# A change to a kernel

A Trainium2 kernel in raw Bass. Each change is traced through the code before it is run; then its result is given, and at the end why.

## The inputs

From the reference program:

~~~python
D_MODEL = 1024
BATCH = 1
SEQ = 256
DEPTH = 2
D_MIX = D_MODEL
GROUP_W = D_MIX // 4
ROPE_THETA = 500000.0
NORM_EPS = 1e-6
Q_BLOCK = 128
NEG = -1e30
FORCE = 1e4
F32 = jnp.float32
MLA_HEADS = 4
MLA_NOPE = 64
MLA_ROPE = 32
MLA_V = GROUP_W // MLA_HEADS
MLA_Q_RANK = 192
MLA_KV_RANK = 128
NSA_HEADS = 4
NSA_HD = GROUP_W // NSA_HEADS
NSA_ROT = NSA_HD // 4
CMP_STRIDE = 16
CMP_LEN = 2 * CMP_STRIDE
SEL_LEN = 64
SEL_TOPN = 16
WINDOW = 512
LRU_W = GROUP_W
LRU_BLOCKS = 4
LRU_BW = LRU_W // LRU_BLOCKS
LRU_C = 8.0
CONV_W = 4
SSD_HEADS = 4
SSD_HD = GROUP_W // SSD_HEADS
SSD_GROUPS = 2
SSD_STATE = 128
SSD_CHUNK = 128
SSD_DI = SSD_HEADS * SSD_HD
SSD_XBC = SSD_DI + 2 * SSD_GROUPS * SSD_STATE
MLA_COLS = MLA_Q_RANK + MLA_KV_RANK + MLA_ROPE
NSA_COLS = NSA_HEADS * NSA_HD + 6 * NSA_HD + 3 * NSA_HEADS
LRU_COLS = 2 * LRU_W
SSD_COLS = SSD_DI + SSD_XBC + SSD_HEADS
IN_COLS = MLA_COLS + NSA_COLS + LRU_COLS + SSD_COLS
D_FF = 3584
N_EXPERTS = 8
TOP_K = 2
~~~

The reference program's inputs, by name, type and shape:

~~~text
x: float32 [1, 256, 1024]
positions: int32 [256]
norm_mix: float32 [2, 1024]
w_in: float32 [2, 1024, 2544]
mla_q_norm: float32 [2, 192]
mla_w_uq: float32 [2, 192, 384]
mla_kv_norm: float32 [2, 128]
mla_w_ukv: float32 [2, 128, 512]
nsa_cmp_pe: float32 [2, 2, 32, 64]
nsa_w_cmp: float32 [2, 2, 2048, 64]
lru_conv_w: float32 [2, 4, 256]
lru_conv_b: float32 [2, 256]
lru_w_gate: float32 [2, 2, 4, 64, 64]
lru_b_gate: float32 [2, 2, 256]
lru_lambda: float32 [2, 256]
ssd_conv_w: float32 [2, 4, 768]
ssd_conv_b: float32 [2, 768]
ssd_dt_bias: float32 [2, 4]
ssd_a_log: float32 [2, 4]
ssd_d: float32 [2, 4]
group_norm: float32 [2, 4, 256]
w_out: float32 [2, 1024, 1024]
norm_ffn: float32 [2, 1024]
ffn_w_gate: float32 [1, 1024, 3584]
ffn_w_up: float32 [1, 1024, 3584]
ffn_w_down: float32 [1, 3584, 1024]
moe_router: float32 [1, 1024, 8]
moe_w_gate: float32 [1, 8, 1024, 3584]
moe_w_up: float32 [1, 8, 1024, 3584]
moe_w_down: float32 [1, 8, 3584, 1024]
norm_final: float32 [1024]
~~~

## The kernel

This version passes the check below. Parts that the changes do not touch are left out, as marked.

~~~python
from contextlib import ExitStack
import numpy as np
import concourse.bass as bass
from concourse import mybir
F32 = mybir.dt.float32
F32R = mybir.dt.float32r
I32 = mybir.dt.int32
U32 = mybir.dt.uint32
BF16 = mybir.dt.bfloat16
ALU = mybir.AluOpType
ACT = mybir.ActivationFunctionType
AX = mybir.AxisListType
P = 128
# ... lines 14 to 18 left out
HD, NROT, NH = 64, 16, 4
CSTRIDE, CLEN = 16, 32
SSD_H, SSD_G = 4, 2
GW = 256
RING = 7
SLOT = 2048
FC = 512
SPLIT = 3
W_OUT_ORDER = (2, 0, 3, 1)
def trunk(nc, x, positions, norm_mix, w_in, mla_q_norm, mla_w_uq, mla_kv_norm, mla_w_ukv, nsa_cmp_pe,
# ... lines 29 to 32 left out
    S = x.shape[1]
    L = norm_mix.shape[0]
    TB = S // P
    KT = D // P
    FF = ffn_w_gate.shape[2]
    NCH = FF // FC
    FT = FC // P
    NE = moe_w_gate.shape[1]
    NC = S // CSTRIDE - 1
# ... lines 42 to 59 left out
    with ctx:
# ... lines 61 to 68 left out
        ones = sb("ones", [P, P])
# ... lines 70 to 73 left out
        kcT = sb("kcT", [P, NC])
        vc = sb("vc", [P, HD])
# ... lines 76 to 81 left out
        w_cmp = sb("w_cmp", [P, CLEN, HD])
        pe_row = sb("pe_row", [CLEN, L, P])
        pe_t = sb("pe_t", [P, L, CLEN])
# ... lines 85 to 104 left out
        flag = sb("flag", [P, 1])
# ... lines 106 to 120 left out
        xbc = work[:, 3 * (3 + S):9 * (3 + S)].rearrange("p (i t) -> p i t", i=6)[:, :, 0:S]
        yd = work[:, 0:TB * GW].rearrange("p (t c) -> p t c", t=TB)
        xraw = take(6, 3 + S)
# ... lines 124 to 158 left out
        cin = slot1[:, 0:CLEN * NC].rearrange("p (j n) -> p j n", j=CLEN)
        xtok, xdt, dec1 = (slot1[:, CLEN * NC + i * TB * GW:CLEN * NC + (i + 1) * TB * GW] for i in range(3))
        xtok, xdt = (v.rearrange("p (t c) -> p t c", t=TB) for v in (xtok, xdt))
# ... lines 162 to 186 left out
        oa = take(TB, GW)
# ... lines 188 to 196 left out
        lt1, lt2 = (hn[:, 1, i * 2 * S:(i + 1) * 2 * S].rearrange("p (i t) -> p i t", i=2) for i in range(2))
        lrstd = lt2[:, 0, :]
        la, ld, lb, lgate = (hT[:, 2 * i:2 * i + 2, :] for i in range(4))
# ... lines 200 to 247 left out
        for_act, act_took = sem("for_act"), sem("act_took")
        lam_args, lam_logs, half_b_ready = sem("lam_args"), sem("lam_logs"), sem("half_b_ready")
        rope_args, trig_ready = sem("rope_args"), sem("trig_ready")
        ms_ready, rstd_ready = sem("ms_ready"), sem("rstd_ready")
# ... lines 252 to 254 left out
        qk_roped, nsa_roped, cin_ready, gate_th = sem("qk_roped"), sem("nsa_roped"), sem("cin_ready"), sem("gate_th")
        cmp_ready, rows_ready, masked = sem("cmp_ready"), sem("rows_ready"), sem("masked")
        o_ready, yn_ready, yT_ready = sem("o_ready"), sem("yn_ready"), sem("yT_ready")
        lru_conv, ssd_conv = sem("lru_conv"), sem("ssd_conv")
        lru_vec, lru_act, ssd_vec, ssd_act = sem("lru_vec"), sem("lru_act"), sem("ssd_vec"), sem("ssd_act")
# ... lines 260 to 323 left out
        mark = {}
        block = ctx.enter_context(nc.Block())
        @block.tensor
        def _(pe):
            gave, given, used_banks = [0, 0], [0, 0], [0, 0]
# ... lines 329 to 332 left out
            def bank(pool):
                k = 4 * pool + used_banks[pool] % 4
                used_banks[pool] += 1
                claim(k)
                return banks[k]
# ... lines 338 to 342 left out
            def give(mm, who, b):
                given[who] += 1
                s = (for_dve, for_act)[who]
                mm.then_inc(s, 1)
                taken(who, b, s, given[who])
# ... lines 348 to 380 left out
            def ffn(n, base, x_hi, x_lo, u0, s0, more=None):
# ... lines 382 to 393 left out
                def down(c, h):
                    if h == 0:
                        pe.wait_ge(hidT_lo_ready, s0 + n * (c + 1))
                    last = c == NCH - 1 and h == 1
# ... lines 398 to 443 left out
            for l in range(L):
# ... lines 445 to 447 left out
                def by_token(p, n, between=None):
                    b = [bank(1), bank(1)]
                    for h in range(2):
                        if h == 1 and between is not None:
                            between()
                        for low in (False, True):
                            w = parts_of(p, p, h, low).rearrange("p (k n) -> p k n", k=4)
                            for tb in range(TB):
                                t = slice(tb * P, (tb + 1) * P)
                                for k in range(4):
                                    mm = products3(b[tb][:, 0:n], hT_hi[:, 4 * h + k, t], hT_lo[:, 4 * h + k, t],
                                                   w[:, k, 0:n], h == 0 and k == 0, h == 1 and k == 3, low)
                                if h == 1 and low and tb == 0:
# ... lines 461 to 467 stand in the diff
                            pe.wait_ge(hT_lo_ready, 8 * l + 2 * h + 2)
                        for low in (False, True):
                            w = parts_of(p, p, h, low).rearrange("p (k n) -> p k n", k=4)
                            for i in range(4):
                                o = b[i][:, 0:S]
                                for k in range(4):
                                    start, stop = h == 0 and k == 0, h == 1 and k == 3
                                    if z and i >= 2:
                                        t = slice((i - 2) * P, (i - 1) * P)
                                        mm = products3(o, hT_hi[:, 4 * h + k, t], hT_lo[:, 4 * h + k, t],
                                                       w[:, k, GW:2 * GW], start, stop, low)
                                        continue
                                    wk = w[:, k, i * P:(i + 1) * P]
                                    mm = pe.matmul(o, wk, hT_hi[:, 4 * h + k, :],
                                                   start=start and not low, stop=stop and low)
                                    if not low:
# ... lines 484 to 489 stand in the diff
                                given_by_unit(p + 2, who, b[3])
                            if after is not None and (h, low) in after:
                                after[h, low]()
                def turn_latents():
                    pe.wait_ge(cn_ready, l + 1)
                    b = bank(0)
# ... lines 496 to 499 left out
                    give(mm, 0, b)
                    b = bank(0)
# ... lines 502 to 540 left out
                def turn_qk():
                    pe.wait_ge(qk_roped, l + 1)
                    for src in (qtok, kcat):
                        for hp in range(2):
                            b = bank(0)
                            for i in range(2):
                                for tb in range(TB):
                                    mm = pe.transpose(b[0:QK, (2 * i + tb) * P:(2 * i + tb + 1) * P],
                                                      src[:, tb, 2 * hp + i, :], ident[:, :])
                            give(mm, 1, b)
                    mark["qk", l] = gave[1]
                def scores(n):
                    br, tb = AJ[n]
                    t0, t1 = tb * P, (tb + 1) * P
# ... lines 555 to 561 stand in the diff
                    for g in range(4 // per):
                        b = bank(0)
                        pe.matmul(b[:, 0:per * nk].rearrange("p (h k) -> p h k", h=per), ident_b[:, :], bias,
                                  start=True, stop=False)
                        for i in range(per):
                            h = g * per + i
                            q, k = {"mla": (qT[0:QK, h, t0:t1], kT[0:QK, h, 0:nk]),
                                    "cmp": (nqT[0:HD, h, t0:t1], kcT[0:HD, :]),
                                    "sel": (nqT[0:HD, h, t0:t1], ksT[0:HD, 0:nk]),
                                    "win": (nqT[0:HD, h, t0:t1], kwT[0:HD, 0:nk])}[br]
                            mm = pe.matmul(b[:, i * nk:(i + 1) * nk], q, k, start=False, stop=(i == per - 1))
                        give(mm, 1, b)
                    mark["scores", l, n] = gave[1]
                def turn_probs(n, pool=1):
                    br, tb = AJ[n]
                    pe.wait_ge(act_took, mark["scores", l, n])
                    nb = 1 if br == "cmp" else tb + 1
                    if br == "cmp":
                        pe.wait_ge(masked, 2 * l + tb + 1)
                    rows = NC if br == "cmp" else P
                    for g in range(nb):
                        b = bank(pool)
                        for i in range(4):
                            h, kb = divmod(4 * g + i, nb)
                            mm = pe.transpose(b[0:rows, i * P:(i + 1) * P],
                                              prob[:, n % 2, h, kb * P:kb * P + rows], ident[:, :])
                        give(mm, 1, b)
                    mark["probT", l, n] = gave[1]
# ... lines 590 to 596 stand in the diff
                    for h in range(4):
                        for kb in range(nb):
                            i = h * nb + kb
                            rows = NC if br == "cmp" else P
                            v = {"mla": vtok[:, kb, h, :], "cmp": vc[0:NC, :],
                                 "sel": utok[:, kb, KV0 + 3 * HD:KV0 + 4 * HD],
                                 "win": utok[:, kb, KV0 + 5 * HD:KV0 + 6 * HD]}[br]
                            mm = pe.matmul(b[:, h * HD:(h + 1) * HD], probT[0:rows, n % 2, i * P:(i + 1) * P], v,
# ... lines 605 to 624 stand in the diff
                    for g in range(2):
                        b = bank(1)
                        for i in range(2):
                            mm = pe.matmul(b[:, i * S:(i + 1) * S], lru_w[:, l, g, i, :], xb[:, i, :], start=True,
                                           stop=True)
                        give(mm, 1, b)
                    mark["lgate", l] = gave[1]
                def ssd_sums():
                    pe.wait_ge(ssd_act, 2 * l + 2)
                    b = bank(0)
                    for tb in range(TB):
                        for i in range(2):
                            mm = pe.transpose(b[:, tb * GW + i * P:tb * GW + (i + 1) * P],
                                              xbc[:, i, tb * P:(tb + 1) * P], ident[:, :])
                    give(mm, 0, b)
                    pe.wait_ge(ssd_vec, 4 * l + 2)
                    b = bank(0)
                    pe.matmul(b[:, 0:SSD_H], upper[:, :], dts[:, 5, 0, :], start=True, stop=True)
                    pe.matmul(b[:, SSD_H:2 * SSD_H], ones[:, :], dts[:, 5, 0, :], start=True, stop=False)
                    give(pe.matmul(b[:, SSD_H:2 * SSD_H], upper[:, :], dts[:, 5, 1, :], start=False, stop=True), 0, b)
                    for hp in range(2):
                        b = bank(1)
                        for i in range(2):
                            h = 2 * hp + i
                            da = [dts[:, 5, tb, h:h + 1].broadcast_to([P, P]) for tb in range(TB)]
                            pe.matmul(b[:, i * S:i * S + P], da[0], upper[:, :], start=True, stop=True)
                            pe.matmul(b[:, i * S + P:(i + 1) * S], da[0], ones[:, :], start=True, stop=False)
                            mm = pe.matmul(b[:, i * S + P:(i + 1) * S], da[1], upper[:, :], start=False, stop=True)
                        give(mm, 1, b)
                    mark["dec", l] = gave[1]
                def ssd_cb():
                    for sb_ in range(TB):
                        b = bank(0)
                        n = S - sb_ * P
                        for g in range(SSD_G):
                            mm = pe.matmul(b[:, g * n:(g + 1) * n], xbc[:, 2 + g, sb_ * P:(sb_ + 1) * P],
                                           xbc[:, 4 + g, sb_ * P:S], start=True, stop=True)
                        give(mm, 0, b)
# ... lines 663 to 673 left out
                def lru_square():
                    pe.wait_ge(lru_act, 5 * l + 4)
                    b = bank(0)
                    for i in range(2):
                        mm = pe.matmul(b[:, 0:S], ones[:, :], lt1[:, i, :], start=(i == 0), stop=(i == 1))
                    give(mm, 0, b)
# ... lines 680 to 688 left out
                def project_output(i):
# ... lines 690 to 693 left out
                    last = i == 3
                    order = [(tb, low) for tb in range(TB) for low in (False, True)] if last else \
                        [(tb, low) for low in (False, True) for tb in range(TB)]
                    for tb, low in order:
                        w = parts_of(p, p, i, low).rearrange("p (k n) -> p k n", k=2)
                        for half in range(2):
                            for k in range(2):
                                kk, t = 2 * W_OUT_ORDER[i] + k, slice(tb * P, (tb + 1) * P)
                                mm = products3(banks[4 + 2 * tb + half][:, :], yT_hi[:, kk, t], yT_lo[:, kk, t],
                                               w[:, k, half * 512:(half + 1) * 512], i == 0 and k == 0,
                                               last and k == 1, low)
                        if last and low and tb == 0:
                            mm.then_inc(proj_done, 1)
                    mm.then_inc(units_used, 1)
                by_channel(p, 0, 0, first=True)
                by_token(p + 2, UA)
                mark["ua", l] = gave[1]
                lru_gates()
                by_token(p + 4, UB + SSD_H, between=turn_latents)
# ... lines 713 to 737 stand in the diff
                        project_output(0)
                products(6)
                turn_probs(7, 0)
                turn_output(2)
# ... lines 742 to 747 left out
                pe.wait_ge(act_took, gave[1])
                pe.wait_ge(dve_took, gave[0])
# ... lines 750 to 831 left out
        def _(sp):
# ... lines 833 to 850 left out
            def first_loads(l, wg, wu, wd):
                for at in range(3):
                    wait_free(BASE_FFN[l] + at)
                    if at == 0:
                        sp.wait_ge(dve_took, mark["pv", l, 1])
                    if at == 1:
                        sp.wait_ge(ssd_vec, 4 * l + 4)
                    if at == 2:
                        sp.wait_ge(act_took, mark["probT", l, len(AJ) - 1])
                        out_load(l, 3)
                        sp.wait_ge(dve_took, mark["pv", l, len(AJ) - 1])
# ... lines 862 to 865 left out
            def ffn_load(wg, wu, wd, at, p):
                (w, c), h = FFN_ORDER[at // 2], at % 2
                if w == "down":
                    r0 = c * FC + h * 256
                    dst, src = slot_r(p), wd[r0:r0 + 256, :]
                else:
                    dst = slot_k(p)
                    src = (wg if w == "gate" else wu)[h * 512:(h + 1) * 512, c * FC:(c + 1) * FC]
                sp.dma_start(dst, src.rearrange("(k p) n -> p k n", p=P)).then_inc(slot_full[p % RING], 16)
# ... lines 875 to 883 left out
            def rows(name, src, n, cols=P):
                r0 = PR[name]
                sp.dma_start(prow[r0:r0 + n, :, 0:cols], src).then_inc(prow_in, 16)
# ... lines 887 to 925 left out
        def _(pool):
            chain = [0]
            def link(ins):
                chain[0] += 1
                ins.then_inc(pool_chain, 1)
                pool.wait_ge(pool_chain, chain[0])
            pool.dma_start(pos_i[:, :], positions.rearrange("(t p) -> p t", p=P),
                           allow_slow_non_contiguous=True).then_inc(pos_in, 16)
            def mixer_weights(l):
                pool.dma_start(w_uq[:, :, :], mla_w_uq[l].rearrange("(i p) n -> p i n", p=96)).then_inc(mixw_in, 16)
                pool.dma_start(w_ukv[:, :], mla_w_ukv[l]).then_inc(mixw_in, 16)
                for i in range(2):
                    pool.dma_start(w_cmp[i * HD:(i + 1) * HD, :, :],
                                   nsa_w_cmp[l, i].rearrange("(j d) e -> d j e", d=HD)).then_inc(mixw_in, 16)
# ... lines 940 to 965 left out
            def roots(c0, n):
# ... lines 967 to 969 left out
                pool.tensor_tensor(rstd[:, c0:c0 + n], stat[:, c0:c0 + n], minus_half[:, 0:n], ALU.pow)\
                    .then_inc(rstd_ready, 1)
            for l in range(L):
# ... lines 973 to 975 left out
                if l == 0:
                    for i, src in enumerate((ssd_dt_bias, ssd_a_log, ssd_d)):
                        pool.dma_start(ssd_par[:, :, i, :], src[:, :].partition_broadcast(P)).then_inc(misc_in, 16)
# ... lines 979 to 985 left out
                if l == 0:
# ... lines 987 to 990 left out
                    pool.wait_ge(*filled_by[0][mark["cmp", 0] - 1][:2])
# ... lines 992 to 1024 left out
        def _(act):
            chain = [0]
            took = [0]
            def link(ins):
                chain[0] += 1
                ins.then_inc(act_chain, 1)
                act.wait_ge(act_chain, chain[0])
            def filled():
                s, value, b = filled_by[1][took[0]]
                act.wait_ge(s, value)
                took[0] += 1
                return b
# ... lines 1037 to 1045 left out
            def split(p, dmas=1, n=512):
                fills[p % RING] += 16 * dmas
                act.wait_ge(slot_full[p % RING], fills[p % RING])
                if p >= SPLIT:
                    act.wait_ge(units_used, used_before(p))
                dst = w_hi[:, split_slot(p), :].rearrange("p (k n) -> p k n", k=4)
                act.activation(dst[:, :, 0:n], slot_k(p)[:, :, 0:n], ACT.Copy).then_inc(hi_ready, 1)
            def split_input(norm):
                for g in range(4):
                    act.wait_ge(dve_took, mark["turned", norm, g])
# ... lines 1056 to 1059 left out
                def split(at):
                    i = (base + at) % RING
                    landed[i] += 16
                    if at < ahead:
                        return
                    act.wait_ge(slot_full[i], fill0 + (filled0[i] + landed[i]))
                    act.wait_ge(units_used, u0 + (at - SPLIT + 1))
                    act.activation(w_hi[:, (base + at) % SPLIT, :], ring[:, i, :], ACT.Copy).then_inc(hi_ready, 1)
# ... lines 1068 to 1091 left out
            for l in range(L):
# ... lines 1093 to 1100 left out
                if l == 0:
                    for tb in range(TB):
                        act.wait_ge(rstd_ready, tb + 1)
# ... lines 1104 to 1120 left out
                def keep_tokens(unit, n):
                    for tb in range(TB):
                        b = filled()
                        act.activation(utok[:, tb, unit * UA:unit * UA + n], b[:, 0:n], ACT.Copy)\
                            .then_inc(act_took, 1)
                    act.wait_ge(act_took, took[0])
# ... lines 1127 to 1133 left out
                for g in range(2):
# ... lines 1135 to 1138 left out
                    e.then_inc(act_took, 1)
                act.wait_ge(lru_vec, 5 * l + 1)
                act.activation(lgate[:, :, :], lgate[:, :, :], ACT.Tanh, scale=float(np.sqrt(2 / np.pi)))\
                    .then_inc(lru_act, 1)
                split(p + 6)
                act.wait_ge(lru_vec, 5 * l + 2)
                act.activation(lt2[:, :, :], la[:, :, :], ACT.Tanh, scale=0.5)
                act.activation(ld[:, :, :], la[:, :, :], ACT.Exp).then_inc(lru_act, 1)
# ... lines 1147 to 1154 left out
                for tb in range(TB):
# ... lines 1156 to 1158 left out
                    act.activation(qtok[:, tb, :, :], b[:, 0:MLA_H * QK].rearrange("p (h d) -> p h d", h=MLA_H),
                                   ACT.Copy).then_inc(act_took, 1)
                    v = filled()[:, :].rearrange("p (h d) -> p h d", h=MLA_H)
                    act.activation(kcat[:, tb, :, 0:NOPE], v[:, :, 0:NOPE], ACT.Copy)
                    act.activation(vtok[:, tb, :, :], v[:, :, NOPE:], ACT.Copy).then_inc(act_took, 1)
# ... lines 1164 to 1167 left out
                for hp in range(2):
                    b = filled()
                    act.activation(nqT[0:HD, 2 * hp:2 * hp + 2, :],
                                   b[0:HD, :].rearrange("p (h t) -> p h t", h=2), ACT.Copy, scale=HD ** -0.5)\
                        .then_inc(act_took, 1)
                b = filled()
                act.activation(kvcT[:, :], b[:, 0:S], ACT.Copy)
                act.activation(ksT[0:HD, :], b[0:HD, S:2 * S], ACT.Copy).then_inc(act_took, 1)
                b = filled()
                act.activation(kwT[0:HD, :], b[0:HD, 0:S], ACT.Copy).then_inc(act_took, 1)
                for i in range(4):
                    b = filled()
                    act.activation(xraw[:, i, 3:3 + S], b[:, 0:S], ACT.Copy).then_inc(act_took, 1)
                act.wait_ge(lru_vec, 5 * l + 3)
                act.activation(lb[:, :, :], lb[:, :, :], ACT.Sqrt).then_inc(lru_act, 1)
                for dst, scale in ((qT, QK ** -0.5), (kT, 1.0)):
                    for hp in range(2):
                        b = filled()
                        act.activation(dst[0:QK, 2 * hp:2 * hp + 2, :],
                                       b[0:QK, :].rearrange("p (h t) -> p h t", h=2), ACT.Copy, scale=scale)\
                            .then_inc(act_took, 1)
                def exps(n):
# ... lines 1190 to 1193 left out
                    for g in range(4 // per):
# ... lines 1195 to 1199 left out
                        e.then_inc(act_took, 1)
                def turned_probs(n):
# ... lines 1202 to 1204 left out
                    if n >= 2:
                        act.wait_ge(*filled_by[0][mark["pv", l, n - 2] - 1][:2])
                    rows = NC if br == "cmp" else P
                    for i in range(1 if br == "cmp" else tb + 1):
                        b = filled()
                        act.activation(probT[0:rows, n % 2, i * 512:(i + 1) * 512], b[0:rows, :], ACT.Copy)\
                            .then_inc(act_took, 1)
                def split_output(i):
                    q = W_OUT_ORDER[i]
                    if q == 2:
                        act.wait_ge(yT_ready, l + 1)
                    else:
                        act.wait_ge(dve_took, mark["yT", l, 2 if q == 3 else q])
                    act.activation(yT_hi[:, 2 * q:2 * q + 2, :], yT[:, 2 * q:2 * q + 2, :], ACT.Copy)\
                        .then_inc(yT_hi_ready, 1)
                exps(0)
                for i in range(2):
                    b = filled()
                    act.activation(xraw[:, 4 + i, 3:3 + S], b[:, 0:S], ACT.Copy).then_inc(act_took, 1)
# ... lines 1224 to 1243 stand in the diff
                            for i in range(2):
                                h = 2 * hp + i
                                act.activation(dec0[:, h, :], b[:, i * S:(i + 1) * S], ACT.Exp,
                                               bias=nacs[:, 0, h:h + 1])
# ... lines 1248 to 1266 stand in the diff
                act.wait_ge(o_ready, l + 1)
                for tb in range(TB):
                    mean_square(5 * l + 3, 2 + tb, ob[:, tb, :], GW, junk[:, 0, :])
                split(p + 13)
                split_output(3)
# ... lines 1272 to 1286 left out
            def weighted_output(u0, jobs_before):
                act.wait_ge(units_used, u0)
                act.wait_ge(to_ready, jobs_before + 1)
                for half in range(2):
                    act.activation(ysb[:, half * 512:(half + 1) * 512], banks[4 + half][:, :], ACT.Copy,
                                   scale=slot_w[:, 0:1]).then_inc(y_ready, 1)
# ... lines 1293 to 1322 left out
        def _(dve):
            chain = [0]
            took = [0]
            def link(ins):
                chain[0] += 1
                ins.then_inc(dve_chain, 1)
                dve.wait_ge(dve_chain, chain[0])
            counts = {}
            def signal(ins, name, s):
                counts[name] = counts.get(name, TB if name == "hn" else 0) + 1
                ins.then_inc(s, 1)
                dve.wait_ge(s, counts[name])
            def filled():
                s, value, b = filled_by[0][took[0]]
                dve.wait_ge(s, value)
                took[0] += 1
                return b
            def take_bank(ins):
                ins.then_inc(dve_took, 1)
                dve.wait_ge(dve_took, took[0])
# ... lines 1343 to 1348 left out
            def rope_start():
# ... lines 1350 to 1358 left out
                for i in range(2):
# ... lines 1360 to 1362 left out
                    src = ang
                    for part in PARTS:
# ... lines 1365 to 1367 left out
                        src = rr
# ... lines 1369 to 1380 left out
            def normed(l2, turn_set):
                for tb in range(TB if l2 else 0):
                    dve.wait_ge(rstd_ready, 8 * (l2 // 2) + 6 * (l2 % 2) + tb + 1)
# ... lines 1384 to 1408 left out
            def split(p, n=512):
                dve.wait_ge(hi_ready, p + 1)
                hi = w_hi[:, split_slot(p), :].bitcast(F32).rearrange("p (k n) -> p k n", k=4)
                dst = w_lo[:, split_slot(p), :].rearrange("p (k n) -> p k n", k=4)
                dve.tensor_tensor(dst[:, :, 0:n], slot_k(p)[:, :, 0:n], hi[:, :, 0:n], ALU.subtract)\
                    .then_inc(lo_ready, 1)
            def add_sums(tb):
                for half in range(2):
                    r = xres[:, tb, half * 512:(half + 1) * 512]
                    ins = dve.tensor_tensor(r, r, banks[4 + 2 * tb + half][:, :], ALU.add)
# ... lines 1419 to 1423 left out
                def split(at):
                    if at < ahead:
                        return
                    dve.wait_ge(hi_ready, u0 + (at + 1))
                    v = (base + at) % SPLIT
                    dve.tensor_tensor(w_lo[:, v, :], ring[:, (base + at) % RING, :], w_hi[:, v, :].bitcast(F32),
                                      ALU.subtract).then_inc(lo_ready, 1)
# ... lines 1431 to 1463 left out
            for l in range(L):
# ... lines 1465 to 1493 left out
                def conv(dst, raw, w, bias_, n, lo, hi):
                    for i in range(lo, hi):
                        link(dve.tensor_scalar(dst[:, i, :], raw[:, i, 0:S], pcol(l, w, i), pcol(l, bias_, i),
                                               ALU.mult, ALU.add))
                        for t in range(1, 4):
                            ins = dve.scalar_tensor_tensor(out=dst[:, i, :], in0=raw[:, i, t:t + S],
                                                           scalar=pcol(l, w, n * t + i), in1=dst[:, i, :],
                                                           op0=ALU.mult, op1=ALU.add)
                            if not (t == 3 and i == hi - 1):
                                link(ins)
                    return ins
# ... lines 1505 to 1518 left out
                signal(dve.tensor_tensor(lgate[:, :, :], lgate[:, :, :], g, ALU.mult), "lru_vec", lru_vec)
                split(p + 5, UB + SSD_H)
                dve.wait_ge(act_took, mark["ua", l])
                dve.wait_ge(rstd_ready, 8 * l + 3)
# ... lines 1523 to 1532 left out
                dve.wait_ge(act_took, mark["lgate", l])
# ... lines 1534 to 1549 left out
                dve.wait_ge(act_took, mark["u", l])
# ... lines 1551 to 1560 left out
                dve.wait_ge(lru_act, 5 * l + 2)
# ... lines 1562 to 1564 left out
                link(dve.tensor_scalar(lt2[:, :, :], lb[:, :, :], -0.5, 1.0, ALU.mult, ALU.add))
                signal(dve.scalar_tensor_tensor(out=lb[:, :, :], in0=lb[:, :, :], scalar=0.0,
                                                in1=ld[:, :, :], op0=ALU.max, op1=ALU.mult),
                       "lru_vec", lru_vec)
                split(p + 8)
                link(dve.scalar_tensor_tensor(out=lt1[:, :, :], in0=lth[:, 2:4, :], scalar=1.0, in1=xb[:, :, :],
                                              op0=ALU.add, op1=ALU.mult))
                dve.wait_ge(act_took, mark["qkv", l])
                sh = [P, TB, MLA_H, ROPE // 2]
                v = qtok[:, :, :, NOPE:QK]
                link(rope((v[:, :, :, 0:16], v[:, :, :, 16:32]), trig[:, 1, :, :].unsqueeze(2).broadcast_to(sh),
                          trig[:, 0, :, :].unsqueeze(2).broadcast_to(sh), sh))
# ... lines 1577 to 1586 stand in the diff
                    per = 4 if br == "cmp" else 512 // nk
                    gs = 4 // per
                    for g in range(gs):
                        s_, v_, b = filled_by[1][mark["scores", l, n] - gs + g]
# ... lines 1591 to 1595 left out
                def mask_cmp(n):
                    tb = AJ[n][1]
                    dve.wait_ge(act_took, mark["scores", l, n])
# ... lines 1599 to 1601 left out
                def outputs(n):
                    br, tb = AJ[n]
                    dve.wait_ge(act_took, mark["scores", l, n])
# ... lines 1605 to 1614 left out
                    if br in ("win", "cmp"):
                        ins = dve.tensor_tensor(ob[:, tb, :], ob[:, tb, :], ot[:, :], ALU.add)
# ... lines 1617 to 1620 left out
                def scaled(i, src, c0):
                    for tb in range(TB):
                        ins = dve.tensor_scalar(yn[:, i, tb, :], src[:, tb, :], rstd[:, c0 + tb:c0 + tb + 1], None,
                                                ALU.mult)
                        if tb == 0:
                            link(ins)
                        else:
                            signal(ins, "yn", yn_ready)
                def turned_output(grp):
                    b = filled()
                    gain = par[:, l, PR["grp"] + 2 * grp:PR["grp"] + 2 * grp + 2].unsqueeze(2)\
                        .broadcast_to([P, 2, S])
                    take_bank(dve.tensor_tensor(yT[:, 2 * grp:2 * grp + 2, :],
                                                b[:, :].rearrange("p (k t) -> p k t", k=2), gain, ALU.mult))
                def split_output(i):
                    dve.wait_ge(yT_hi_ready, 4 * l + i + 1)
                    q = W_OUT_ORDER[i]
                    dve.tensor_tensor(yT_lo[:, 2 * q:2 * q + 2, :], yT[:, 2 * q:2 * q + 2, :],
# ... lines 1639 to 1653 stand in the diff
                dve.wait_ge(lam_logs, 3)
                link(dve.scalar_tensor_tensor(out=dts[:, 4, :, :], in0=dts[:, 0, :, :], scalar=0.0,
                                              in1=dts[:, 3, :, :], op0=ALU.max, op1=ALU.add))
                signal(dve.scalar_tensor_tensor(out=dts[:, 5, :, :], in0=dts[:, 4, :, :], scalar=-1.0,
                                                in1=neg_a[:, l:l + 1, :].broadcast_to([P, TB, SSD_H]),
                                                op0=ALU.mult, op1=ALU.mult), "ssd_vec", ssd_vec)
                for n in range(1, len(AJ)):
                    score_rows(n)
# ... lines 1662 to 1694 stand in the diff
                        signal(dve.tensor_copy(flag[:, 0:1], ones[:, 0:1]), "ssd_vec", ssd_vec)
                        for tb in range(TB):
# ... lines 1697 to 1702 stand in the diff
                            ins = dve.scalar_tensor_tensor(out=yT[:, 4 + i, :], in0=lgate[:, i, :],
                                                           scalar=pcol(l, "grp", 4 + i), in1=lrstd[:, :],
                                                           op0=ALU.mult, op1=ALU.mult)
                            if i == 0:
# ... lines 1707 to 1713 stand in the diff
                            link(dve.scalar_tensor_tensor(out=d, in0=d, scalar=1.0, in1=tri, op0=ALU.min, op1=ALU.mult))
                        for d, w in ((dec0, S), (dec1, P)):
                            b = filled()
                            for g_ in range(SSD_G):
                                v = d[:, 2 * g_:2 * g_ + 2, :]
                                sc = b[:, g_ * w:(g_ + 1) * w].unsqueeze(1).broadcast_to([P, 2, w])
                                ins = dve.tensor_tensor(v, v, sc, ALU.mult)
                                if g_ == 0:
# ... lines 1722 to 1740 stand in the diff
                outputs(6)
                split(p + 11)
                split_output(1)
                dve.wait_ge(rstd_ready, 8 * l + 5)
                scaled(2, yd, 4 * (5 * l + 2))
# ... lines 1746 to 1748 left out
                split_output(2)
                dve.wait_ge(rstd_ready, 8 * l + 6)
                scaled(1, ob, 4 * (5 * l + 3) + 2)
# ... lines 1752 to 1824 left out
            def gathered(jobs_before):
                dve.wait_ge(xg_done, jobs_before + 1)
                for i in range(2):
                    gain = par[:, 1, PR["ffn"] + 4 * i:PR["ffn"] + 4 * i + 4].unsqueeze(2).broadcast_to([P, 4, P])
                    ins = dve.tensor_tensor(xg[:, 4 * i:4 * i + 4, :],
# ... lines 1830 to 1864 left out
            def add_combined(tb, b0, blocks_before):
                dve.wait_ge(comb_done, blocks_before + 1)
                for half in range(2):
                    r = xres[:, tb, half * 512:(half + 1) * 512]
                    ins = dve.tensor_tensor(r, r, banks[b0 + half][:, :], ALU.add)
# ... lines 1870 to 1903 left out
            for tb in range(TB):
                dve.wait_ge(rstd_ready, 8 * L + tb + 1)
# ... lines 1906 to 1924 left out
~~~

## The check

Each version is built for the chip and then run in the instruction-level simulator with its race detector on. The run must end, and the outputs must be finite and agree with the reference within bounds. A version can fail by a data race, a semaphore race, a deadlock, NaN or inf, wrong values, a read of memory that it has not written, or a refusal by the build. The simulator fills memory that was never written with NaN and refuses most reads of bytes that still belong to an earlier tile.

## Change 1, to the kernel above

~~~diff
--- before.py
+++ after.py
@@ -461,7 +461,7 @@
                                     give(mm, 1, b[0])
                         mm.then_inc(units_used, 1)
                     given_by_unit(p + 2, 1, b[1])
-                def by_channel(p, pool, who, z=False, first=False, after=None):
+                def by_channel(p, pool, who, z=False, first=False, after=None, between=None):
                     b = [bank(pool) for _ in range(4)]
                     for h in range(2):
                         if first:
@@ -484,6 +484,8 @@
                                         pe.matmul(o, wk, hT_lo[:, 4 * h + k, :], start=False, stop=False)
                                 if h == 1 and low and i < 3:
                                     give(mm, who, b[i])
+                                if h == 1 and between is not None:
+                                    between(4 * low + i)
                             if low:
                                 mm.then_inc(units_used, 1)
                             if h == 1 and low:
@@ -555,7 +557,7 @@
                     nk = NC if br == "cmp" else t1
                     pe.wait_ge(act_took, mark["qk", l])
                     if br == "cmp":
-                        pe.wait_ge(cmp_ready, 2 * l + 1)
+                        pe.wait_ge(cmp_ready, l + 1)
                     per = 4 if br == "cmp" else 512 // nk
                     bias = (cmbias[:, tb, :] if br == "cmp" else cbias[:, P - tb * P:2 * P]).unsqueeze(1)\
                         .broadcast_to([P, per, nk])
@@ -590,7 +592,7 @@
                 def products(n):
                     br, tb = AJ[n]
                     if br == "cmp":
-                        pe.wait_ge(cmp_ready, 2 * l + 2)
+                        pe.wait_ge(cmp_ready, l + 1)
                     pe.wait_ge(act_took, mark["probT", l, n])
                     b = bank(0)
                     nb = 1 if br == "cmp" else tb + 1
@@ -605,20 +607,20 @@
                                            start=(kb == 0), stop=(kb == nb - 1))
                     give(mm, 0, b)
                     mark["pv", l, n] = gave[0]
-                def compressed_keys():
-                    pe.wait_ge(cin_ready, l + 1)
-                    b = bank(0)
-                    for j in range(CLEN):
-                        mm = pe.matmul(b[0:HD, 0:NC], w_cmp[0:HD, j, :], cin[0:HD, j, :], start=(j == 0),
-                                       stop=(j == CLEN - 1))
-                    give(mm, 0, b)
-                def compressed_values():
-                    b = bank(0)
-                    for j in range(CLEN):
-                        mm = pe.matmul(b[0:NC, 0:HD], cin[HD:P, j, :], w_cmp[HD:P, j, :], start=(j == 0),
-                                       stop=(j == CLEN - 1))
-                    give(mm, 0, b)
-                    mark["cmp", l] = gave[0]
+                def compress(eighth):
+                    if eighth == 0:
+                        pe.wait_ge(cin_ready, l + 1)
+                        compressed[:] = [bank(0), bank(0)]
+                    keys, values = compressed
+                    for j in range(4 * eighth, 4 * eighth + 4):
+                        last = j == CLEN - 1
+                        mk = pe.matmul(keys[0:HD, 0:NC], w_cmp[0:HD, j, :], cin[0:HD, j, :], start=(j == 0), stop=last)
+                        mv = pe.matmul(values[0:NC, 0:HD], cin[HD:P, j, :], w_cmp[HD:P, j, :], start=(j == 0),
+                                       stop=last)
+                    if eighth == 7:
+                        give(mk, 0, keys)
+                        give(mv, 0, values)
+                        mark["cmp", l] = gave[0]
                 def lru_gates():
                     pe.wait_ge(lru_conv, l + 1)
                     pe.wait_ge(misc_in, 16 * N_MISC)
@@ -713,25 +715,23 @@
                 mark["u", l] = gave[1]
                 by_channel(p + 6, 0, 1, after={(0, True): up_project, (1, False): turn_nsa})
                 mark["xraw", l] = gave[1]
-                by_channel(p + 8, 1, 1, z=True, after={(0, False): turn_qk, (1, False): lambda: scores(0)})
+                compressed = []
+                by_channel(p + 8, 1, 1, z=True, after={(0, False): turn_qk, (1, False): lambda: scores(0)},
+                           between=compress)
                 mark["z", l] = gave[1]
                 p += 10
                 for n in range(1, len(AJ)):
                     scores(n)
                     if n >= 2:
                         products(n - 2)
-                    if n == 1:
-                        compressed_keys()
                     turn_probs(n - 1, 0 if n == 7 else 1)
                     if n == 2:
-                        compressed_values()
+                        lru_square()
                     if n == 3:
-                        lru_square()
+                        ssd_sums()
                     if n == 4:
-                        ssd_sums()
+                        ssd_cb()
                     if n == 5:
-                        ssd_cb()
-                    if n == 6:
                         ssd_products()
                     if n == 7:
                         turn_output(0)
@@ -1224,20 +1224,19 @@
                 for tb in range(TB):
                     b = filled()
                     act.activation(zs[:, tb, :], b[:, 0:GW], ACT.Copy).then_inc(act_took, 1)
+                act.wait_ge(lru_vec, 5 * l + 4)
+                act.activation(lt1[:, :, :], lgate[:, :, :], ACT.Square, scale=GW ** -0.5).then_inc(lru_act, 1)
                 for n in range(1, len(AJ)):
                     exps(n)
                     turned_probs(n - 1)
                     if n == 1:
-                        act.wait_ge(lru_vec, 5 * l + 4)
-                        act.activation(lt1[:, :, :], lgate[:, :, :], ACT.Square, scale=GW ** -0.5).then_inc(lru_act, 1)
-                    if n == 2:
                         act.wait_ge(ssd_conv, l + 1)
                         act.activation(xbc[:, :, :], xbc[:, :, :], ACT.Silu)
                         act.activation(zs[:, :, :], zs[:, :, :], ACT.Silu).then_inc(ssd_act, 1)
-                    if n == 3:
+                    if n == 2:
                         act.wait_ge(lru_vec, 5 * l + 5)
                         act.activation(lrstd[:, :], lrstd[:, :], ACT.Sqrt).then_inc(lru_act, 1)
-                    if n == 4:
+                    if n == 3:
                         act.wait_ge(ssd_vec, 4 * l + 3)
                         for hp in range(2):
                             b = filled()
@@ -1248,19 +1247,20 @@
                                 e = act.activation(dec1[:, h, :], b[:, i * S + P:(i + 1) * S], ACT.Exp,
                                                    bias=nacs[:, 1, h:h + 1])
                             e.then_inc(act_took, 1)
+                    if n == 4:
                         act.wait_ge(dve_took, mark["pv", l, 1])
                         for tb in range(TB):
                             mean_square(5 * l + 3, tb, oa[:, tb, :], GW, junk[:, 0, :])
-                    if n == 5:
                         split_output(0)
                         split(p + 10)
+                    if n == 5:
+                        split(p + 11)
                     if n == 6:
-                        split(p + 11)
-                    if n == 7:
-                        split_output(1)
                         act.wait_ge(ssd_vec, 4 * l + 4)
                         for tb in range(TB):
                             mean_square(5 * l + 2, tb, yd[:, tb, :], GW, junk[:, 1, :])
+                    if n == 7:
+                        split_output(1)
                 turned_probs(7)
                 split(p + 12)
                 split_output(2)
@@ -1577,10 +1577,26 @@
                 kpe = utok[:, :, QR + KVR:QR + KVR + ROPE].unsqueeze(2).broadcast_to([P, TB, MLA_H, ROPE])
                 signal(dve.tensor_copy(kcat[:, :, :, NOPE:QK], kpe), "qk_roped", qk_roped)
                 split(p + 9)
+                dve.wait_ge(act_took, mark["nsa", l])
+                for i in range(2):
+                    src = kvcT[:, 16 * i:16 * i + 16 * NC].rearrange("p (n j) -> p j n", j=16)
+                    pos = pe_t[:, l, 16 * i:16 * i + 16].unsqueeze(2).broadcast_to([P, 16, NC])
+                    ins = dve.tensor_tensor(cin[:, 16 * i:16 * i + 16, :], src, pos, ALU.add)
+                    if i == 0:
+                        link(ins)
+                    else:
+                        signal(ins, "cin", cin_ready)
                 link(dve.scalar_tensor_tensor(out=lgate[:, :, :], in0=lgate[:, :, :], scalar=1.0, in1=g,
                                               op0=ALU.add, op1=ALU.mult))
+                dve.wait_ge(lru_act, 5 * l + 3)
+                link(dve.scalar_tensor_tensor(out=lb[:, :, :], in0=lb[:, :, :], scalar=0.5, in1=lt1[:, :, :],
+                                              op0=ALU.mult, op1=ALU.mult))
+                for i in range(2):
+                    link(dve.tensor_tensor_scan(la[:, i, :], lt2[:, i, :], lb[:, i, :], 0.0, ALU.mult, ALU.add))
+                signal(dve.scalar_tensor_tensor(out=lgate[:, :, :], in0=lgate[:, :, :], scalar=0.5, in1=la[:, :, :],
+                                                op0=ALU.mult, op1=ALU.mult), "lru_vec", lru_vec)
                 dve.wait_ge(act_took, mark["xraw", l])
-                link(conv(xbc, xraw, "scw", "scb", 6, 0, 2))
+                link(conv(xbc, xraw, "scw", "scb", 6, 0, 3))
                 def score_rows(n):
                     br, tb = AJ[n]
                     nk = NC if br == "cmp" else (tb + 1) * P
@@ -1639,15 +1655,7 @@
                                       yT_hi[:, 2 * q:2 * q + 2, :].bitcast(F32), ALU.subtract)\
                         .then_inc(yT_lo_ready, 1)
                 score_rows(0)
-                dve.wait_ge(act_took, mark["nsa", l])
-                for i in range(2):
-                    src = kvcT[:, 16 * i:16 * i + 16 * NC].rearrange("p (n j) -> p j n", j=16)
-                    pos = pe_t[:, l, 16 * i:16 * i + 16].unsqueeze(2).broadcast_to([P, 16, NC])
-                    ins = dve.tensor_tensor(cin[:, 16 * i:16 * i + 16, :], src, pos, ALU.add)
-                    if i == 0:
-                        link(ins)
-                    else:
-                        signal(ins, "cin", cin_ready)
+                link(conv(xbc, xraw, "scw", "scb", 6, 3, 4))
                 dve.wait_ge(gate_th, l + 1)
                 link(dve.tensor_scalar(gates[:, :, :], gates[:, :, :], 0.5, 0.5, ALU.mult, ALU.add))
                 dve.wait_ge(ssd_act, 2 * l + 1)
@@ -1662,33 +1670,22 @@
                     if n == 7:
                         mask_cmp(6)
                     if n == 1:
-                        dve.wait_ge(lru_act, 5 * l + 3)
-                        link(dve.scalar_tensor_tensor(out=lb[:, :, :], in0=lb[:, :, :], scalar=0.5, in1=lt1[:, :, :],
-                                                      op0=ALU.mult, op1=ALU.mult))
-                        for i in range(2):
-                            link(dve.tensor_tensor_scan(la[:, i, :], lt2[:, i, :], lb[:, i, :], 0.0, ALU.mult, ALU.add))
-                        signal(dve.scalar_tensor_tensor(out=lgate[:, :, :], in0=lgate[:, :, :], scalar=0.5,
-                                                        in1=la[:, :, :], op0=ALU.mult, op1=ALU.mult),
-                               "lru_vec", lru_vec)
-                        link(conv(xbc, xraw, "scw", "scb", 6, 2, 4))
                         b = filled()
                         take_bank(dve.tensor_copy(kcT[0:HD, :], b[0:HD, 0:NC]))
+                        b = filled()
+                        take_bank(dve.tensor_copy(vc[0:NC, :], b[0:NC, 0:HD]))
                         signal(dve.tensor_copy(flag[:, 0:1], ones[:, 0:1]), "cmp", cmp_ready)
+                        dve.wait_ge(act_took, mark["z", l])
+                        signal(conv(xbc, xraw, "scw", "scb", 6, 4, 6), "ssd_conv", ssd_conv)
                     if n >= 2:
                         outputs(n - 2)
                     if n == 2:
-                        dve.wait_ge(act_took, mark["z", l])
-                        signal(conv(xbc, xraw, "scw", "scb", 6, 4, 6), "ssd_conv", ssd_conv)
-                        b = filled()
-                        take_bank(dve.tensor_copy(vc[0:NC, :], b[0:NC, 0:HD]))
-                        signal(dve.tensor_copy(flag[:, 0:1], ones[:, 0:1]), "cmp", cmp_ready)
-                    if n == 3:
                         b = filled()
                         take_bank(dve.tensor_scalar(lrstd[:, :], b[:, 0:S], EPS, None, ALU.add))
                         signal(dve.tensor_copy(flag[:, 0:1], ones[:, 0:1]), "lru_vec", lru_vec)
-                    if n == 4:
-                        b_x, b = filled(), None
-                        take_bank(dve.tensor_copy(xtok[:, :, :], b_x[:, :].rearrange("p (t c) -> p t c", t=TB)))
+                    if n == 3:
+                        b = filled()
+                        take_bank(dve.tensor_copy(xtok[:, :, :], b[:, :].rearrange("p (t c) -> p t c", t=TB)))
                         b = filled()
                         take_bank(dve.tensor_scalar(nacs[:, :, :], b[:, 0:TB * SSD_H].rearrange("p (t h) -> p t h", t=TB),
                                                     -1.0, None, ALU.mult))
@@ -1697,6 +1694,7 @@
                             link(dve.tensor_tensor(xdt[:, tb, :].rearrange("p (h d) -> p h d", h=SSD_H),
                                                    xtok[:, tb, :].rearrange("p (h d) -> p h d", h=SSD_H),
                                                    dts[:, 4, tb, :].unsqueeze(2).broadcast_to([P, SSD_H, HD]), ALU.mult))
+                    if n == 4:
                         dve.wait_ge(lru_act, 5 * l + 5)
                         link(dve.reciprocal(lrstd[:, :], lrstd[:, :]))
                         for i in range(2):
@@ -1707,7 +1705,6 @@
                                 link(ins)
                             else:
                                 signal(ins, "yT", yT_ready)
-                    if n == 5:
                         dve.wait_ge(act_took, mark["dec", l])
                         tri = upper[:, :].unsqueeze(1).broadcast_to([P, SSD_H, P])
                         for d in (dec0[:, :, 0:P], dec1[:, :, :]):
@@ -1722,19 +1719,20 @@
                                     link(ins)
                             take_bank(ins)
                         signal(dve.tensor_copy(flag[:, 0:1], ones[:, 0:1]), "dec", dec_ready)
-                    if n == 6:
-                        split_output(0)
+                    if n == 5:
                         for tb in range(TB):
                             link(dve.tensor_tensor(yd[:, tb, :].rearrange("p (h d) -> p h d", h=SSD_H),
                                                    xtok[:, tb, :].rearrange("p (h d) -> p h d", h=SSD_H),
                                                    ssd_par[:, l, 2, :].unsqueeze(2).broadcast_to([P, SSD_H, HD]), ALU.mult))
-                        dve.wait_ge(rstd_ready, 8 * l + 4)
-                        scaled(0, oa, 4 * (5 * l + 3))
-                        split(p + 10)
                         for tb in range(TB):
                             b = filled()
                             take_bank(dve.tensor_tensor(yd[:, tb, :], yd[:, tb, :], b[:, 0:GW], ALU.add))
                         signal(dve.tensor_tensor(yd[:, :, :], yd[:, :, :], zs[:, :, :], ALU.mult), "ssd_vec", ssd_vec)
+                    if n == 6:
+                        split_output(0)
+                        split(p + 10)
+                        dve.wait_ge(rstd_ready, 8 * l + 4)
+                        scaled(0, oa, 4 * (5 * l + 3))
                     if n == 7:
                         turned_output(0)
                 mask_cmp(7)
~~~

### Trace

1. Hunks, in order.
 - PE `by_channel`: gains `between`, called for each `i` when `h == 1`.
 - PE `scores` and `products`: `cmp_ready` threshold becomes `l + 1`.
 - PE: `compressed_keys` and `compressed_values` become `compress(eighth)`, with two pool-0 banks held open, reading `cin` and `w_cmp`.
 - PE schedule: `lru_square`, `ssd_sums`, `ssd_cb` and `ssd_products` move one `n` earlier.
 - ACT: Square of `lgate`, the Silus, Sqrt, `dec` exps, mean squares and splits move.
 - DVE before `score_rows(0)`: `cin`, the LRU scan and conv 2 move up.
 - DVE after it: conv 3.
 - DVE loop: `kcT` and `vc` are both taken at n=1 under one `cmp` signal, and later blocks move one `n` earlier.

2. `between` indices. For `low` False the calls are 0..3, for `low` True 4..7. Eighth 0 covers j=0..3 with `start` at j=0, eighth 3 covers j=12..15, and eighth 7 covers j=28..31 with `stop` at 31. All 32 terms are accumulated. The `continue` in the z branch belongs to the `k` loop, so `between` also runs for i=2 and 3. Keys and values are in two separate banks, so neither `start` clears the other's bits. Closed.

3. Could `mm` be disturbed? `compress` names its instructions `mk` and `mv`, so `mm.then_inc(units_used, 1)` still marks z's last matmul. The matmul `mk` is before `mv`, and matmuls complete in program order, so the two `for_dve` increments are ordered. `mark["cmp", l]` is the later one, which keeps Pool's reload of `w_cmp` behind both. Closed.

4. `cmp_ready` count. DVE signals once per layer, after both copies: 1 at l=0, 2 at l=1. The waits are `l + 1`. Both `take_bank` calls wait for their own completion before the flag copy. Closed.

5. Can PE reach `cin_ready` at eighth 0? DVE writes `cin` after `split(p + 9)` and after `act_took >= mark["nsa", l]`. `turn_nsa` was issued inside `by_channel(p + 6, ...)`, earlier on PE. DVE needs nothing from the second half of z for this. `lru_act 5l+3` comes from ACT's Sqrt, which needs `xraw` of the finished p+6 units and `lru_vec 5l+3`, already signalled. Closed.

6. Order of gives to DVE against `filled()`. PE gives keys, values; n=2 pv0, square; n=3 pv1, x, sums; n=4 pv2, two cb; n=5 pv3 and the products; n=6 pv4. DVE takes kcT, vc; n=2 outputs(0), lrstd; n=3 outputs(1), xtok, nacs; n=4 outputs(2), two cb; n=5 outputs(3), two yd banks; n=6 outputs(4). These agree. On ACT, `dec` follows `turned_probs(2)` at n=3, as PE issues it. Closed for order; the number of banks still has to be counted.

7. Pool 0 has four banks: `k = 4 * pool + used_banks[pool] % 4`. Call the first bank of `turn_qk` A; it takes A, A+1, A+2, A+3 (mod 4), all given to ACT. `compress(0)` takes A for keys and A+1 for values. Their previous contents are `qk`, which ACT takes independently of this. `scores(0)` runs after `(1, False)`, between eighths 3 and 4, and takes the next banks while A and A+1 are open. z itself holds pool 1.

8. How many banks do `scores(0)` and `scores(1)` take? The table `AJ` is left out, but ACT waits for `mark["pv", l, 1]` and then reads `oa[:, tb, :]` for both `tb`. The MLA jobs are therefore n=0 and n=1, one for each `tb`. `nk` is 128 for tb=0 and 256 for tb=1, so `per = 512 // nk` is 4 and 2, and `4 // per` gives 1 and 2 banks. In either order the sum is 3. With tb=0 first, `scores(0)` takes A+2 and `scores(1)` takes A+3 and then A. With tb=1 first, `scores(0)` takes A+2 and A+3, and `scores(1)` takes A. Either way the last bank of `scores(1)` is the keys' bank.

9. Has anyone released bank A by then? `bank` calls `claim(k)`, whose body is left out. `give` records `taken(who, b, s, given[who])`, and `dve_took` is the only release DVE makes through `take_bank`. Reuse of A must therefore await DVE's take of the keys. PE has issued `give(mk, 0, keys)` at eighth 7, so the data is available. Does DVE take it without needing `scores(1)`?

10. DVE after `score_rows(0)`: conv 3, gates, the dt work, then
 `for n in range(1, len(AJ)):` / `score_rows(n)` and only later, under `if n == 1:`, `b = filled()` with `take_bank(dve.tensor_copy(kcT...))`.
 `score_rows(1)` walks `for g in range(gs)` over `filled_by[1][mark["scores", l, n] - gs + g]`, fetching semaphore, value and bank for each group. Its last group is the bank that `scores(1)` fills last, which is A. The wait itself is in the omitted lines, but `s_, v_` are fetched for that purpose, and row statistics cannot be had before the fill.

11. The cycle at l=0: PE, at the last `bank(0)` of `scores(1)`, waits for the keys' `dve_took`. DVE, in `score_rows(1)`, waits for the `for_act` increment attached to that same score bank's last matmul. DVE's queue is in order and the keys' copy is behind `score_rows(1)`. Can ACT free PE? No: A's last user is DVE, and ACT's `exps(1)` also needs `scores(1)`. Nothing else advances `dve_took` to that count.

12. Cross-check with the old order. `compressed_keys()` came after `scores(1)`, so `scores(0)` and `scores(1)` used three pool-0 banks and the keys used the fourth. The next claim, in `scores(2)`, came when DVE could already pass `score_rows(1)` and take the keys. The old code therefore had no such cycle; moving two open banks ahead makes five claims from four banks.

13. Remaining places. ACT's Square into `lt1` waits for `lru_vec 5l+4`, signalled after DVE's read of `lt1` was linked. The `lru_vec` sequence stays 4 then 5. The conv ranges 0..2, 3 and 4..5 cover six channels, and the last waits for `mark["z", l]`. In conv 3, `hi - 1` is 3, so its final instruction is covered by the outer `link`. `cin` is written earlier into `slot1`; earlier users of `slot1` are in omitted lines, so nothing is concluded there.

14. Weighing: indices, counts and take order hold. The bank ring does not: PE needs the keys' bank to finish `scores(1)`, and DVE needs `scores(1)` before it releases the keys. This follows from queue order on every schedule and is met in layer 0, before the later moved blocks. The unprinted bodies of `claim` and the wait in `score_rows` are the only reservation. The forecast is a deadlock.

Verdict before the run: it deadlocks (chance of passing: 7 in 100).

### Result

The version deadlocked.

~~~text
DeadlockException: Deadlock detected!
simulate(): machine quiescent with 29 timeline(s) still parked — deadlock:
  core 0 I-5580: parked on SemWait { wait: SyncWait { sync_type: semaphore, id: 121, ant_name: Some("dve_took"), wait_mode: sem_ge_imm, wait_value: Some(16), wait_reg: None }, receive_overhead_ns: 0 }
  core 0 I-6480: parked on SemWait { wait: SyncWait { sync_type: semaphore, id: 129, ant_name: Some("ms_ready"), wait_mode: sem_ge_imm, wait_value: Some(8), wait_reg: None }, receive_overhead_ns: 35 }
  core 0 I-652: parked on SemWait { wait: SyncWait { sync_type: semaphore, id: 121, ant_name: Some("dve_took"), wait_mode: sem_ge_imm, wait_value: Some(12), wait_reg: None }, receive_overhead_ns: 29 }
[cut]
~~~

## Trying a fix

Steps 9 to 11 found it. The cut message fits: `dve_took` 12 is likely the keys' take, 16 then `mark["pv", 0, 1]`, four takes later; `ms_ready` 8 follows. DVE can take both compression banks before `score_rows(1)`; hoisting the takes keeps the interleaving.

~~~diff
--- before.py
+++ after.py
@@ -1666,4 +1666,9 @@
                                                 in1=neg_a[:, l:l + 1, :].broadcast_to([P, TB, SSD_H]),
                                                 op0=ALU.mult, op1=ALU.mult), "ssd_vec", ssd_vec)
+                b = filled()
+                take_bank(dve.tensor_copy(kcT[0:HD, :], b[0:HD, 0:NC]))
+                b = filled()
+                take_bank(dve.tensor_copy(vc[0:NC, :], b[0:NC, 0:HD]))
+                signal(dve.tensor_copy(flag[:, 0:1], ones[:, 0:1]), "cmp", cmp_ready)
                 for n in range(1, len(AJ)):
                     score_rows(n)
@@ -1671,9 +1676,4 @@
                         mask_cmp(6)
                     if n == 1:
-                        b = filled()
-                        take_bank(dve.tensor_copy(kcT[0:HD, :], b[0:HD, 0:NC]))
-                        b = filled()
-                        take_bank(dve.tensor_copy(vc[0:NC, :], b[0:NC, 0:HD]))
-                        signal(dve.tensor_copy(flag[:, 0:1], ones[:, 0:1]), "cmp", cmp_ready)
                         dve.wait_ge(act_took, mark["z", l])
                         signal(conv(xbc, xraw, "scw", "scb", 6, 4, 6), "ssd_conv", ssd_conv)
~~~

PE gives keys and values at eighth 7, before `scores(1)`, so DVE can take both without any later score bank, and the claim of A clears. Keys and values still come first in `filled()` order, and `cmp_ready` still rises once per layer. Later pool-0 claims find their banks released by earlier DVE or ACT work. The remaining risk is a buffer overlap in the left-out layouts, such as that of `dec0`, which the deadlock hid; a pass is more likely. Chance of passing: 77 in 100.

The patched version passed the check.

The pass confirms that taking both compression banks before `score_rows(1)` removes the circular wait; the patched version was not run on a chip. The patch cures the fault and keeps the interleaving and the single `cmp_ready` signal. DVE's row statistics for job 1 now stand behind two copies and a flag copy. The `dec0` overlap was a guess at left-out layouts, and the check found none. Which engine each parked wait belongs to stays unconfirmed.

## Why change 1 failed

The rule comes from the code: pool 0 is a ring of four banks, so the fourth claim after a bank's own takes the same bank again, and PE waits there until the taker has released it. That release must not stand, in the taker's in-order queue, behind a wait for the fill that needs it. Before the change, `compressed_keys()` claimed its bank after `scores(1)`, which protected these lines.

A chip would likely hang as well (not run). The Trainium skill's "Debugging Trainium Hangs" lists unsatisfiable semaphore waits as a cause of hangs.

The trace in hindsight. The forecast was right, and by the real cause. Steps 7 to 11 decided it, and they hold, as do the take order in step 6 and the count of the old order in step 12. Step 1 is too broad where it says that the later DVE blocks move one `n` earlier: the `lrstd` reciprocal block stays at n=4, and `split_output(0)`, `scaled(0, ...)` and `split(p + 10)` stay at n=6. The forecast does not rest on this. Steps 9 and 10 rested on the unseen bodies of `claim` and `score_rows`, and step 8 inferred jobs 0 and 1 from the wait on `mark["pv", l, 1]`. The pass of the patched version, which moves only the two copies and their signal, bears these out. It also settles, for the simulator, the `slot1` doubt in step 13. No second fault showed.

To carry over. When accumulation banks from a rotating pool are opened earlier, count the claims up to their reuse and check that the releasing engine can take them before its in-order queue waits for the instruction that reuses the bank.
